# A change to a kernel

A Trainium2 kernel in Tile. Each change is traced through the code before it is run; then its result is given, and at the end why.

## The inputs

From the reference program:

~~~python
D_MODEL = 1024
BATCH = 1
SEQ = 512
DEPTH = 1
RET_HEADS = 4
RET_QK_DIM = 128
RET_V_DIM = 256
RET_CHUNK = 128
RET_QK_WIDTH = RET_HEADS * RET_QK_DIM
RET_V_WIDTH = RET_HEADS * RET_V_DIM
ROPE_BASE = 10000.0
SGU_GROUPS = 4
SGU_GROUP_DIM = 256
SGU_CHUNK = 128
SGU_WIDTH = SGU_GROUPS * SGU_GROUP_DIM
IN_WIDTHS = (RET_QK_WIDTH, RET_QK_WIDTH, RET_V_WIDTH, RET_V_WIDTH, SGU_WIDTH, SGU_WIDTH, D_MODEL, D_MODEL)
IN_WIDTH = 7168
IN_SPLITS = (512, 1024, 2048, 3072, 4096, 5120, 6144)
PEER_HEADS = 8
PEER_N_KEYS = 128
PEER_N_EXPERTS = PEER_N_KEYS * PEER_N_KEYS
PEER_KEY_DIM = 256
PEER_HALF = PEER_KEY_DIM // 2
PEER_TOPK = 16
PEER_TOKEN_BLOCK = 128
N_MOD = 6
EPS = 1e-6
_first_inputs = first_inputs
_narrow_inputs = first_inputs
DEPTH_2 = 2
CTX_LEN = 256
GRID_W = 64
BLOCK = 128
WINDOW = 128
NEG_INF = -1e30
H_A = 8
HKV_A = 2
G_A = H_A // HKV_A
HD_A = 64
SCALE_A = HD_A ** -0.5
H_B = 8
Q_LORA = 384
KV_LORA = 256
NOPE_B = 64
ROPE_B = 32
V_B = 64
W_C = 512
def setup_inputs(seed=0):
    out = dict(first_inputs(seed))
    for name, value in second_inputs(seed + 1).items():
        if name != "x":
            out[name + "_2"] = value
    return out
def setup_inputs(seed=0):
    import zlib
    import numpy as np
    out = dict(_drawn_inputs(seed))
    spreads = {}
    factors = {'c_2': 2.751,
     'ctx_2': 42.282,
     'c_ctx_2': 41.87,
     'b_mod_2': 8.0,
     'g_pre_2': 8.0,
     'g_post_2': 8.0,
     'sink_2': 8.0,
     'g_qa_2': 64.0,
     'w_qb_2': 37.139,
     'g_kva_2': 64.0,
     'w_kvb_2': 36.604,
     'conv_w_2': 2.753}
    for name, (base, spread) in spreads.items():
        noise = np.random.default_rng([zlib.crc32(name.encode()), seed]).standard_normal(out[name].shape)
        drawn = base * np.exp(spread * noise) if base else spread * noise
        out[name] = jnp.asarray(drawn.astype(out[name].dtype))
    for name, factor in factors.items():
        out[name] = (out[name] * factor).astype(out[name].dtype)
    return out
~~~

## The kernel

This version passes the check below. Parts that the changes do not touch are left out, as marked.

~~~python
from contextlib import ExitStack
from itertools import chain, cycle, repeat
import numpy as np
import concourse.bass as bass
import concourse.tile as tile
from concourse import mybir
F32 = mybir.dt.float32
F32R = mybir.dt.float32r
F16 = mybir.dt.float16
BF16 = mybir.dt.bfloat16
I32 = mybir.dt.int32
U32 = mybir.dt.uint32
AF = mybir.ActivationFunctionType
OP = mybir.AluOpType
AX = mybir.AxisListType
PSUM = bass.MemoryType.PSUM
R1, R2, R3, R4, R5 = 0.6, 0.7, 0.7, 0.38, 1.0
PC = 2
T = 512
TC = 256
TN = (2, 2, 3)
OE = ()
E3 = 1
NG = 4
R6 = 0.08
HP = 0
HF = 0
E4 = 0
ROWS = [(0, 0, 1, 16), (16, 1, 1, 8), (24, 2, 2, 8), (40, 4, 4, 4), (56, 8, 8, 1)]
HALVES = [(0, 256), (256, 512)]
TX = T + TC
D = 1024
EPS = 1e-6
GS = 32768.0
RS = 1024.0
SA = 64 ** -0.5
SB = 96 ** -0.5
class Kern:
    def __init__(self, tc, a, out, dbg):
        self.tc, self.nc, self.a, self.out, self.dbg = tc, tc.nc, a, out, dbg
        self.es = ExitStack()
# ... lines 42 to 44 left out
        self.ov = ("cs", 2)
    def pool(self, name, bufs=1, space=None, scope=None):
        kw = {} if space is None else {"space": space}
        return (scope or self.es).enter_context(self.tc.tile_pool(name=name, bufs=bufs, **kw))
    def load(self, dst, src):
        self.nc.sync.dma_start(dst, src)
    def store(self, dst, src):
        self.nc.scalar.dma_start(dst, src)
    def mm3(self, ps, lh, ll, rh, rl, first, last):
        mm = self.nc.tensor.matmul
        mm(ps, lh, rh, start=first, stop=False)
        mm(ps, lh, rl, start=False, stop=False)
        mm(ps, ll, rh, start=False, stop=last)
# ... lines 58 to 61 left out
    def fm(self, ps, w, c0, m, x, lo=0, hi=T):
        kc = w[0].shape[1]
        parts = HALVES if self.halves and hi - lo == T else [(lo, hi)]
        for a, b in parts:
            self.chain(ps[:, a - lo:b - lo], [(w[0][:, k, c0:c0 + m], w[1][:, k, c0:c0 + m], x[0][:, k, a:b], x[1][:, k, a:b])
                                              for k in range(kc)])
# ... lines 68 to 71 left out
    def split(self, hi, lo, x, psum=False, pool=True):
        nc = self.nc
        nc.scalar.copy(hi, x)
        eng = nc.vector if psum or not pool else nc.gpsimd
        eng.tensor_tensor(lo, x, hi.bitcast(F32), op=OP.subtract)
    def wload(self, ws, src, kc, n):
        pool, bufs, tag = ws[4] if len(ws) > 4 else (ws[0], ws[1], ws[3])
        c = kc // PC if kc % PC == 0 and tag in self.fine else kc
        raw = []
        for k in range(0, kc, c):
            r = pool.tile([128, c, n], F32, name="wr" + tag, tag="wr" + tag, bufs=bufs)
            self.load(r, src[:, k:k + c, :])
            raw.append(r)
        return raw
    def wsplit(self, ws, raw, kc, n):
# ... lines 87 to 89 left out
        for i, r in enumerate(raw):
            ks = slice(i * c, i * c + c)
            self.split(wh[:, ks, :], wl[:, ks, :], r, pool=ws[3] not in self.dve_lo)
        return wh, wl
    def wget(self, ws, src, kc, n):
        return self.wsplit(ws, self.wload(ws, src, kc, n), kc, n)
    def rsqrt(self, v, n, tag):
        nc, pool = self.nc, self.small
# ... lines 98 to 112 left out
        for k, src in enumerate(srcs):
# ... lines 114 to 122 left out
    def rstd_rows(self, x, kc, nt, sp, ps_fn, tags=(("sqa", 1), ("sq", 2))):
# ... lines 124 to 172 left out
    def build(self):
# ... lines 174 to 188 left out
        self.small = self.pool("small", 2)
# ... lines 190 to 194 left out
        self.ud = [dr.tile([128, T], F32, name="ud%d" % k) for k in range(8)]
        self.cd = [dr.tile([128, 6, 256], F32, name="cd%d" % l) for l in range(2)]
# ... lines 197 to 204 left out
    def first_mixer(self):
        nc, a, x, h = self.nc, self.a, self.x, self.h
        v_, split = self.v_, self.split
        with ExitStack() as s1:
# ... lines 209 to 219 left out
                return pm.tile([128, 512], F32, name="mm", tag="mm")
# ... lines 221 to 238 left out
            with ExitStack() as s0:
# ... lines 240 to 247 left out
                for k in range(8):
# ... lines 249 to 261 left out
                    for i, ps in enumerate(ps0):
                        w, cs = w0[i // 2] if i // 2 < len(w0) else None, slice(i % 2 * 128, i % 2 * 128 + 128)
# ... lines 264 to 267 left out
            with ExitStack() as s2:
                zp = self.pool("zp", scope=s2)
                z = (zp.tile([128, 8, T], F32R, name="zh"), zp.tile([128, 8, T], F32R, name="zl"))
                with ExitStack() as s3:
# ... lines 272 to 284 left out
                    def project(hd):
                        qk = []
                        w = next_w() if hd else None
                        for c in range(2):
# ... lines 289 to 292 left out
                            t2 = rp.tile([128, T], F32, name="t2", tag="ysq", bufs=1)
# ... lines 294 to 297 left out
                            qh = rp.tile([128, T], F32R, name="qh", tag="qh%d" % c, bufs=2)
                            ql = rp.tile([128, T], F32R, name="ql", tag="ql%d" % c, bufs=2)
# ... lines 300 to 311 left out
                    for hd in range(4):
# ... lines 313 to 316 left out
                        for j in range(4):
# ... lines 318 to 326 left out
                            for c in range(2):
                                cs = slice(c * 128, (c + 1) * 128)
# ... lines 329 to 464 left out
    def experts(self):
        nc, a, x, h = self.nc, self.a, self.x, self.h
        self.fine = ("",)
        with ExitStack() as s1:
# ... lines 469 to 472 left out
            cs = ExitStack()
# ... lines 474 to 506 left out
            for g in range(32):
                gt, ht = first if g == 0 else inputs(g)
                ops = []
                for q in range(4):
# ... lines 511 to 522 left out
                    if g < 31:
                        for c in range(8):
                            cs = slice(c * 128, (c + 1) * 128)
# ... lines 526 to 535 left out
            def last(lo, hi):
                for c in range(8):
                    cs = slice(c * 128, (c + 1) * 128)
# ... lines 539 to 568 left out
    def route(self, ws, pu, tick):
        nc, a, h = self.nc, self.a, self.h
        with ExitStack() as s1:
            ip = self.pool("ip", scope=s1)
            pr = self.pool("pr", 1, PSUM, s1)
# ... lines 574 to 583 left out
            with ExitStack() as s2:
# ... lines 585 to 587 left out
                for q in range(16):
# ... lines 589 to 593 left out
                    qf = rp.tile([128, T], F32, name="qf", tag="qf", bufs=2)
# ... lines 595 to 603 left out
            with ExitStack() as s2:
# ... lines 605 to 611 left out
                for n in range(4):
# ... lines 613 to 643 left out
                    src = []
                    for w_, (at, table, cmp) in enumerate(((pos, st16, OP.is_ge), (col, io16, OP.is_equal))):
# ... lines 646 to 650 left out
                        kt = rp.tile([128, 8, 16], F32, name="kt", tag="kt", bufs=8)
# ... lines 652 to 702 left out
        for lo, hi in HALVES:
# ... lines 704 to 729 left out
        for (lo, hi), r1 in zip(HALVES, r1s):
# ... lines 731 to 737 left out
    def win(self, ws, l, n):
        if not isinstance(ws, tuple):
            ws = next(ws)
        off = WOFF[l][n]
        k, w = WSHAPE[n]
        return self.wget(ws, self.a["w2"][off:off + 128 * k * w].rearrange("(p k n) -> p k n", p=128, k=k), k, w)
# ... lines 744 to 746 left out
        ps = mm()
        self.fm(ps[:, :tq], w, 0, 128, h, 0, tq)
        u = sp.tile([128, tq], F32, name="sz", tag=tag, bufs=bufs)
# ... lines 750 to 755 left out
    def gate_of(self, ws, l, b, j, pool, tag, bufs, mm, h, tq):
        w = self.win(ws, l, "g%d_%d" % (b, j))
        ps = mm()
        self.fm(ps[:, :tq], w, 0, 128, h, 0, tq)
        u = pool.tile([128, tq], F32, name="u", tag=tag, bufs=bufs)
        self.nc.scalar.activation(out=u, in_=ps[:, :tq], func=AF.Tanh, scale=0.5)
        return u
    def gates_of(self, ws, l, b, first, mt, yy, gp, mm, h, tq, done=0):
        nc = self.nc
        for j in range(4):
            us = []
            for i in (2 * j, 2 * j + 1):
                if i < done:
                    us.append(gp.tile([128, tq], F32, name="u", tag="u", bufs=3))
                    self.load(us[-1], self.ud[i])
                else:
                    us.append(self.gate_of(ws, l, b, i, gp, "u", 3 if done else 2, mm, h, tq))
                    yield
            w = self.win(ws, l, "wb%d_%d" % (b, j))
            for c in range(2):
                ps = mm()
                self.fm(ps[:, :tq], w, 128 * c, 128, (yy[:, 0], yy[:, 1]), 0, tq)
# ... lines 778 to 787 left out
    def lat_of(self, ws, l, names, g, sp, mm, st, h, tq, dst, raw, tags=(("sqa", 1), ("sq", 2))):
        nc, n = self.nc, len(names)
        for i, nm in enumerate(names):
            w = self.win(ws, l, nm)
            ps = mm()
            self.fm(ps[:, :tq], w, 0, 128, h, 0, tq)
            nc.scalar.copy(raw[i], ps[:, :tq])
            yield
        bps = self.rstd_rows(raw, n, tq // 128, sp, st, tags)
        for i in range(n):
            nc.vector.scalar_tensor_tensor(raw[i], raw[i], g[:, i:i + 1], bps, op0=OP.mult, op1=OP.mult)
            self.split(dst[0][:, i, :], dst[1][:, i, :], raw[i])
# ... lines 800 to 802 left out
    def conv_of(self, ws, l, sp, mm, h, tq, yy):
        nc = self.nc
        for j in range(4):
            cw = self.v_("conv_w_2")[:, 12 * l + 3 * j:12 * l + 3 * j + 3]
            def proj(n):
                w = self.win(ws, l, "%s%d" % (n, j))
                ps = mm()
                self.fm(ps[:, :tq], w, 0, 128, h, 0, tq)
                return ps[:, :tq]
            cs = sp.tile([128, tq], F32, name="cs", tag="cs", bufs=2)
            nc.scalar.copy(cs, proj("cc"))
# ... lines 814 to 817 left out
            nc.vector.tensor_tensor(z[:, 1:tq + 1], cs, proj("uc"), op=OP.mult)
            yield
            nc.vector.tensor_scalar(out=cs, in0=z[:, 0:tq], scalar1=cw[:, 0:1], scalar2=None, op0=OP.mult)
            nc.vector.scalar_tensor_tensor(cs, z[:, 1:tq + 1], cw[:, 1:2], cs, op0=OP.mult, op1=OP.add)
            nc.vector.scalar_tensor_tensor(cs, z[:, 2:tq + 2], cw[:, 2:3], cs, op0=OP.mult, op1=OP.add)
            nc.vector.tensor_tensor(cs, cs, proj("bc"), op=OP.mult)
            yield
            sz = self.silu2(ws, l, "zc%d" % j, sp, "sz", 2, mm, h, tq)
            nc.gpsimd.tensor_tensor(cs, cs, sz, op=OP.mult)
            self.split(yy[:, 0, j, :], yy[:, 1, j, :], cs)
            yield
    def soft(self, sp, ps, lo, hi, scale, sink, tp, pt, t0, slots, rs, es=None):
# ... lines 830 to 836 stand in the diff
        else:
            nc.vector.tensor_scalar(out=nb, in0=mx, scalar1=-scale, scalar2=sink, op0=OP.mult, op1=OP.min)
        p = sp.tile([128, w], F32, name="p", tag="p", bufs=2)
        nc.scalar.activation(out=p, in_=ps[:, lo:hi], func=AF.Exp, bias=nb, scale=scale, accum_out=rs)
        if sink is not None:
            nc.scalar.activation(out=es, in_=sink, func=AF.Exp, bias=nb, scale=-1.0)
        n = w // 128
        i = 0
        while i < n:
            j = i + 1
            while j < n and j < i + 3 and slots[j] == slots[j - 1] + 1:
                j += 1
            t = tp()
            for b in range(i, j):
                nc.tensor.transpose(t[:, (b - i) * 128:(b - i + 1) * 128], p[:, b * 128:(b + 1) * 128], self.ident)
            tv = t[:, :(j - i) * 128].rearrange("p (b q) -> p b q", q=128)
            s = slice(slots[i], slots[i] + j - i)
            self.split(pt[0][:, s, t0:t0 + 128], pt[1][:, s, t0:t0 + 128], tv, psum=True)
            i = j
    def weigh(self, sz, n0, rs, ps, es=None):
        qs = slice(n0 * 128, n0 * 128 + 256)
        nc, b = self.nc, ps()
        hl = [self.small.tile([128, 2, 2, 64], F16, name="rs%d" % i, tag="rsw%d" % i, bufs=1) for i in range(2)]
        r = rs[:, n0:n0 + 2, :]
        if es is not None:
            nc.vector.tensor_tensor(r, r, es[:, n0:n0 + 2, :], op=OP.add)
        nc.vector.reciprocal(r, r)
        r = r.rearrange("p n (e o) -> p n e o", o=1).to_broadcast([128, 2, 2, 64])
        nc.vector.tensor_scalar(out=hl[0], in0=r, scalar1=RS, scalar2=None, op0=OP.mult)
        nc.vector.scalar_tensor_tensor(hl[1], r, RS, hl[0], op0=OP.mult, op1=OP.subtract)
        for i in range(2):
            for k in range(2):
                nc.tensor.matmul(b[:, i * 128:(i + 1) * 128], hl[k][:, i].rearrange("p e c -> p (e c)"), self.identh, start=k == 0, stop=k == 1)
        nc.vector.scalar_tensor_tensor(sz[:, qs], b[:, :256], 1.0 / RS, sz[:, qs], op0=OP.mult, op1=OP.mult)
    def attend(self, sp, o, parts, v, pt, sz, r):
        nc = self.nc
        for i, (b, lo, hi) in enumerate(parts):
            for k in range(2):
                nc.tensor.matmul(o[:, lo:hi], v(b), pt[k][:, b, lo:hi], start=i == 0 and k == 0, stop=i == len(parts) - 1 and k == 1)
        t = sp.tile([128, 256], F32, name="ov", tag=self.ov[0], bufs=self.ov[1])
        nc.scalar.copy(t[r], o[64:128, :])
        nc.vector.tensor_tensor(t[r], t[r], o[0:64, :], op=OP.add)
        nc.gpsimd.tensor_tensor(sz[r], sz[r], t[r], op=OP.mult)
    def latent_attention(self, ws, l, sp, mm, sc, tp, pv, h, tq, kv, nk, kr, yy, bufs, pm, tick=lambda n: None):
        nc = self.nc
        nq, nb = tq // 128, nk // 128
        spans = [(0, T), (T, TX)] if nk == TX else [(0, nk)]
        ql = (sp.tile([128, 3, tq], F32R, name="qlh"), sp.tile([128, 3, tq], F32R, name="qll"))
        raw = [sp.tile([128, tq], F32, name="qlr", tag="qf", bufs=3) for _ in range(3)]
        self.lat(ws, l, ["qlb0", "qlb1", "qlb2"], self.v_("g_qa_2")[:, 3 * l:3 * l + 3], sp, pm, pm, h, tq, ql, raw,
                 tags=(("qh", bufs), ("p", 2)))
        v = sp.tile([128, nb, 8, 2, 64], F32R, name="v", tag="v", bufs=1)
        for j in range(2):
            w = self.win(ws, l, "vb%d" % j)
            for n in range(0, nb, 2):
                ps = pm()
                for i in range(2):
                    self.tm(ps[:, 256 * i:256 * i + 256], w, 0, 256, kv, (n + i) * 128)
                for i in range(2):
# ... lines 896 to 905 stand in the diff
            kn = sp.tile([128, nk], F32, name="kn", tag="kn")
            for lo, hi in spans:
                ps = mm()
                self.fm(ps[:, :hi - lo], w, 0, 128, kv, lo, hi)
                nc.scalar.copy(kn[:, lo:hi], ps[:, :hi - lo])
            return kn
        def nope(pr, mm=mm):
            w = self.win(ws, l, "qn%d" % pr)
# ... lines 914 to 930 stand in the diff
            if pr % 2:
                return
            w = self.win(ws, l, "qr%d" % (pr // 2))
            ps = mm()
            self.fm(ps[:, :tq], w, 0, 128, ql, 0, tq)
            rot[0] = sp.tile([128, tq], F32, name="q2", tag="q2", bufs=1)
# ... lines 937 to 943 stand in the diff
            for n in (n0, n0 + 1):
                qs = slice(n * 128, (n + 1) * 128)
                tick(R6)
                with ExitStack() as st:
                    ps = sc()
                    for lo, hi in spans:
                        self.mm3(ps[:, lo:hi], q[0][:, qs], q[1][:, qs], kt[0][:, lo:hi], kt[1][:, lo:hi], True, True)
                self.soft(sp, ps, 0, nk, SB, None, tp, pt, (n - n0) * 128, list(range(nb)), rs[:, n, e:e + 1])
            self.attend(sp, pv(), [(i, 0, 256) for i in range(nb)], lambda i: v[:, i, 2 * pr + e].rearrange("p i c -> p (i c)"), pt,
                        sz[:, n0 * 128:n0 * 128 + 256], slice(64 * e, 64 * e + 64))
# ... lines 954 to 961 stand in the diff
            if pr == 0:
                rope(0, pm)
                kn = keys(0, pm)
                ps = nope(0, pm)
# ... lines 966 to 972 stand in the diff
            for e in range(2):
                for n0 in range(0, nq, 2):
                    head(pr, e, n0, qs[e], sz, rs)
                    if pr < 3 and e == 0 and n0 == 0:
                        kn = keys(pr + 1)
                        rope(pr + 1)
                        nsz = self.silu2(ws, l, "zb%d" % (pr + 1), sp, "sza", bufs, mm, h, tq)
                if pr < 3:
# ... lines 981 to 987 stand in the diff
        self.nc.scalar.copy(t, src)
        ps = ps_fn()
# ... lines 990 to 1004 stand in the diff
            r = slice(64 * e, 64 * e + 64)
            for i in range(2):
                nc.scalar.copy(kz[e][0][64 * i:64 * i + 64, lo:hi], k[r])
            for i in range(2):
                eng[i].tensor_tensor(kz[e][1][64 * i:64 * i + 64, lo:hi], k[r], kz[e][0][r, lo:hi].bitcast(F32), op=OP.subtract)
    def pack_query(self, q, x, psum):
        nc = self.nc
        for e in range(2):
            r, o = slice(64 * e, 64 * e + 64), slice(64 - 64 * e, 128 - 64 * e)
            nc.scalar.copy(q[e][r], x[r])
            eng = nc.vector if psum or e else nc.gpsimd
            eng.tensor_tensor(q[e][o], x[r], q[e][r].bitcast(F32), op=OP.subtract)
    def window_attention(self, ws, l, sp, mm, sc, tp, pv, h, tq, kz, va, yy, bufs, tick=lambda n: None):
# ... lines 1018 to 1022 left out
        def query(j):
            w = self.win(ws, l, "qa%d" % j)
            ps = mm()
            self.fm(ps[:, :tq], w, 0, 128, h, 0, tq)
            q = (sp.tile([128, tq], F32R, name="aqh", tag="qh", bufs=bufs), sp.tile([128, tq], F32R, name="aql", tag="qlo", bufs=bufs))
            if loc:
                rf = sp.tile([128, T], F32, name="rf", tag="rf", bufs=1)
                self.rope_a(sp, ps, rf)
                self.pack_query(q, rf, False)
            else:
                self.pack_query(q, ps[:, :tq], True)
            return q
        def gate(j):
            return self.silu2(ws, l, "za%d" % j, sp, "sza", bufs, mm, h, tq)
        nq_, nsz = query(0), gate(0)
        tick(3)
        self.halves = False
        for j in range(4):
            q, sz = nq_, nsz
            rs = self.small.tile([128, 4, 2], F32, name="rs", tag="rs", bufs=2)
            es = self.small.tile([128, 4, 2], F32, name="es", tag="es", bufs=2)
            for e in range(2):
                sink = self.nsink[:, 8 * l + j + 4 * e:8 * l + j + 4 * e + 1]
                for n0 in range(0, nq, 2):
# ... lines 1047 to 1049 left out
                    for n in (n0, n0 + 1):
                        qs = slice(n * 128, (n + 1) * 128)
# ... lines 1052 to 1055 left out
                        if loc:
                            ks = slice(blocks[0] * 128, (blocks[-1] + 1) * 128)
                            for i in range(2):
                                mm_(ps[:, lo:T], q[e][:, qs], kz[e][i][:, ks], start=i == 0, stop=False)
# ... lines 1060 to 1062 left out
                        for i in range(2):
                            mm_(ps[:, off:off + TC], q[e][:, qs], kz[e][i][:, off:off + TC], start=i == 0, stop=i == 1)
                        tick(R5)
                        slots = blocks + [vo, vo + 1]
                        used.append(slots)
                        self.soft(sp, ps, lo, off + TC, SA, sink, tp, pt, (n - n0) * 128, slots, rs[:, n, e:e + 1], es[:, n, e:e + 1])
                    both = [b for b in used[0] if b in used[1]]
                    parts = [(b, 0, 256) for b in both]
                    parts += [(b, 0, 128) for b in used[0] if b not in both] + [(b, 128, 256) for b in used[1] if b not in both]
                    self.attend(sp, pv(), parts, lambda b: va[:, b, e].rearrange("p i c -> p (i c)"), pt,
                                sz[:, n0 * 128:n0 * 128 + 256], slice(64 * e, 64 * e + 64))
                    if e:
                        self.weigh(sz, n0, rs, tp, es)
                    if e == 0 and n0 == 0 and j < 3:
                        nq_, nsz = query(j + 1), gate(j + 1)
            self.split(yy[:, 0, j, :], yy[:, 1, j, :], sz)
    def merge(self, wo, l, w_, mt, ot, sp, mm, h, parts, x, st, then=None, tags=(("sqa", 1), ("sq", 2))):
        nc = self.nc
        g = self.gv[:, 8:16]
        nc.vector.tensor_tensor(g, self.mods[l][w_][:, 16:24], self.v_("g_post_2")[:, 8 * l:8 * l + 8], op=OP.mult)
        for lo, hi in parts:
            for k in range(8):
                nc.scalar.activation(out=h[0][:, k, lo:hi], in_=mt[:, k, lo:hi], func=AF.Copy, scale=0.25)
                nc.vector.scalar_tensor_tensor(h[1][:, k, lo:hi], mt[:, k, lo:hi], 0.25, h[0][:, k, lo:hi].bitcast(F32),
                                               op0=OP.mult, op1=OP.subtract)
        for lo, hi in parts:
            for k in range(8):
                w = wo(k)
                ps = mm()
                self.fm(ps[:, :hi - lo], w, 0, 128, h, lo, hi)
                nc.scalar.copy(ot[:, k, lo:hi], ps[:, :hi - lo])
# ... lines 1094 to 1100 left out
    def consts2(self, cst):
        nc, a = self.nc, self.a
        self.nsink = cst.tile([128, 16], F32, name="nsink")
        self.load(self.nsink, a["sink"].to_broadcast([128, 16]))
        nc.vector.tensor_scalar(out=self.nsink, in0=self.nsink, scalar1=-1.0, scalar2=None, op0=OP.mult)
    def context(self, ws, pu, tick):
        nc, a = self.nc, self.a
        with ExitStack() as s1:
# ... lines 1109 to 1112 left out
            def mm():
                tick(R4)
                return pu.tile([128, T], F32, name="cm", tag="u") if next(turn) else psc.tile([128, T], F32, name="cm", tag="m2")
            def sc():
                return psc.tile([128, T], F32, name="cs", tag="sc", bufs=2)
            def tp():
                return psc.tile([128, T], F32, name="ct", tag="tp", bufs=1)
            def pv():
                return psc.tile([128, T], F32, name="cv", tag="pv", bufs=1)[:, :256]
            cp = self.pool("cp", scope=s1)
            tick(E4)
            x = cp.tile([128, 8, TC], F32, name="cx")
            self.load(x, a["ctxT"])
            for l in range(2):
                h = (cp.tile([128, 8, TC], F32R, name="ch", tag="ch"), cp.tile([128, 8, TC], F32R, name="cl", tag="cl"))
# ... lines 1128 to 1130 left out
                with ExitStack() as s2:
                    np_ = self.pool("cn", scope=s2)
                    self.norm_mod(x, 0, TC, h, g, m[:, 0:8], np_, tp)
                with ExitStack() as s2:
                    sp = self.pool("csp", scope=s2)
                    kv = (sp.tile([128, 2, TC], F32R, name="ckh"), sp.tile([128, 2, TC], F32R, name="ckl"))
                    raw = sp.tile([128, 2, TC], F32, name="lr", tag="lr")
                    self.lat(ws, l, ["kvlb0", "kvlb1"], self.v_("g_kva_2")[:, 2 * l:2 * l + 2], sp, mm, tp, h, TC, kv,
                             [raw[:, i, :] for i in range(2)], tags=(("z", 1), ("sz", 2)))
                    self.store(self.cd[l][:, 0:2, :], raw)
# ... lines 1141 to 1149 stand in the diff
                    self.fm(ps[:, :TC], w, 0, 128, h, 0, TC)
                    nc.scalar.copy(ka, ps[:, :TC])
                    self.store(self.cd[l][:, 3, :], ka)
                    vf = sp.tile([128, 2, 128], F32, name="cvf")
                    w = self.win(ws, l, "va")
                    ps = mm()
                    self.fm(ps[:, :TC], w, 0, 128, h, 0, TC)
                    self.token_major(sp.tile([128, TC], F32, name="cvt", tag="cs", bufs=2), ps[:, :TC], tp, 2,
                                     lambda v: nc.scalar.copy(vf, v))
                    self.store(self.cd[l][:, 4, :], vf.rearrange("p n c -> p (n c)"))
                    if l == 1:
                        continue
                    mt = sp.tile([128, 8, TC], F32, name="cmt")
                    y = sp.tile([128, 2, 4, TC], F32R, name="cy", tag="cy")
                    self.conv(ws, l, sp, mm, h, TC, y)
                    self.gates(ws, l, 2, True, mt, y, sp, mm, h, TC)
                    y = sp.tile([128, 2, 4, TC], F32R, name="cy", tag="cy")
                    self.latent_attention(ws, l, sp, mm, sc, tp, pv, h, TC, kv, TC, kr, y, 1, mm)
                    self.gates(ws, l, 1, False, mt, y, sp, mm, h, TC)
                    kz = [[sp.tile([128, TC], F32R, name="ckz%d%d" % (i, k), tag="kt%d%d" % (i, k)) for k in range(2)] for i in range(2)]
                    self.pack_keys(kz, 0, TC, ka)
                    va = sp.tile([128, 2, 2, 2, 64], F32R, name="cv")
                    for n in range(2):
                        self.split(va[:, n, :, 0, :], va[:, n, :, 1, :], vf[:, n, :].rearrange("p (e c) -> p e c", e=2))
                    y = sp.tile([128, 2, 4, TC], F32R, name="cy", tag="cy")
                    self.window_attention(ws, l, sp, mm, sc, tp, pv, h, TC, kz, va, y, 1)
                    self.gates(ws, l, 0, False, mt, y, sp, mm, h, TC)
                    ot = sp.tile([128, 8, TC], F32, name="cot", tag="cy")
                    self.merge(lambda k: self.win(ws, l, "wo%d" % k), l, 1, mt, ot, sp, mm, h, [(0, TC)], x, tp, tags=(("z", 1), ("sz", 2)))
                    if "cl0" in self.dbg:
                        self.load(self.dbg["cl0"], x)
    def second(self):
# ... lines 1182 to 1185 left out
        ws = (self.pool("w2"), PC, 2, "")
        pmm, psc = self.pool("pmm", 1, PSUM), self.pool("psc", 1, PSUM)
        def bank(pool, tag, bufs, n=T):
            return lambda: pool.tile([128, n], F32, name=tag, tag=tag, bufs=bufs)
        mm, sc = bank(pmm, "mm", 1), bank(psc, "sc", 2, 1024)
        for l in range(2):
# ... lines 1192 to 1194 left out
            with ExitStack() as s1:
                lp = self.pool("lt", scope=s1)
                kv = (lp.tile([128, 2, TX], F32R, name="kvh"), lp.tile([128, 2, TX], F32R, name="kvl"))
# ... lines 1198 to 1202 left out
                with ExitStack() as s2:
# ... lines 1204 to 1210 left out
                    for _ in self.gates_of(chain([ws] * 2, repeat(w2)), l, 1, False, mt, yb, sp, gm, h, T, NG):
                        if len(wo) < 8:
                            wo.append(self.win(wp, l, "wo%d" % len(wo)))
# ... lines 1214 to 1232 left out
    def window_part(self, w2, l, mt, kv, mm, sc, bank, s2):
        nc, a, h = self.nc, self.a, self.h
        wg = (self.pool("wg", scope=s2), PC, 2, "g")
        ws = cycle([w2, w2, wg, wg])
        sp = self.pool("aa", scope=s2)
# ... lines 1238 to 1240 left out
        tp, gm, pvb = bank(pp, "tp", 1), bank(pp, "gm", 1), bank(pp, "pv", 1)
        turn = iter([gm, pvb, tp] * 100)
        def pv():
# ... lines 1244 to 1248 left out
        self.cosA = sp.tile([128, T], F32, name="cosA")
        self.load(self.cosA, a["cosA"])
        self.sinA = sp.tile([128, T], F32, name="sinA")
        self.load(self.sinA, a["sinA"])
# ... lines 1253 to 1258 left out
        kz = [[sp.tile([128, TX], F32R, name="kz%d%d" % (i, k)) for k in range(2)] for i in range(2)]
        va = sp.tile([128, 6, 2, 2, 64], F32R, name="va")
        def values(v, lo, psum):
            for n in range(v.shape[1]):
                self.split(va[:, lo + n, :, 0, :], va[:, lo + n, :, 1, :], v[:, n, :].rearrange("p (e c) -> p e c", e=2), psum=psum)
        cx = sp.tile([128, 2, TC], F32, name="cx", tag="rf", bufs=1)
        self.load(cx, self.cd[l][:, 3:5, :])
        self.pack_keys(kz, T, TX, cx[:, 0, :])
        values(cx[:, 1, :].rearrange("p (n c) -> p n c", n=2), 4, False)
        self.halves = True
        first = chain([mm, gm, pvb, tp], cycle([mm, gm]))
        def many():
            return next(first)()
        def rest():
            cx = gp.tile([128, 2, TC], F32, name="cl", tag="u", bufs=2)
            self.load(cx, self.cd[l][:, 0:2, :])
            self.split(kv[0][:, :, T:TX], kv[1][:, :, T:TX], cx)
            raw = [gp.tile([128, T], F32, name="klr", tag="cs", bufs=2) for _ in range(2)]
            yield from self.lat_of(ws, l, ["kvlb0", "kvlb1"], self.v_("g_kva_2")[:, 2 * l:2 * l + 2], gp, gm, gm, h, T,
                                   (kv[0][:, :, 0:T], kv[1][:, :, 0:T]), raw, tags=(("z", 1), ("sz", 2)))
# ... lines 1279 to 1289 left out
        w = self.win(ws, l, "ka")
        ps = many()
        self.fm(ps, w, 0, 128, h)
        rf = sp.tile([128, T], F32, name="rf", tag="rf", bufs=1)
        self.rope_a(sp, ps, rf)
        self.pack_keys(kz, 0, T, rf)
        w = self.win(ws, l, "va")
        ps = many()
        self.fm(ps, w, 0, 128, h)
        self.token_major(sp.tile([128, T], F32, name="vt", tag="t2", bufs=1), ps, sc, 4,
                         lambda v: values(v, 0, True))
        self.window_attention(ws, l, sp, many, sc, tp, pv, h, T, kz, va, ya, 2, tick)
# ... lines 1302 to 1305 left out
    def latent_part(self, ws, l, kv, yb, mm, sc, bank, s2):
        nc, a, h = self.nc, self.a, self.h
        sp = self.pool("bp", scope=s2)
        pp = self.pool("pl", 1, PSUM, s2)
        tp, pv = bank(pp, "tp", 2), bank(pp, "pv", 1, 256)
        turn = cycle([mm, sc])
        def pm():
            return next(turn)()[:, :T]
        self.dve_lo = ("",)
        self.cosB = sp.tile([128, T], F32, name="cosB")
        self.load(self.cosB, a["cosB"])
# ... lines 1317 to 1327 stand in the diff
                    self.store(self.ud[j], self.gate_of(ws, l, 1, j, sp, "qf", 3, mm, h, T))
                yield
        units, due = ahead(), [0.0]
        def tick(n):
            due[0] += n
            while due[0] >= 1:
                due[0] -= 1
                next(units, None)
        self.latent_attention(ws, l, sp, mm, sc, tp, pv, h, T, kv, TX, kr, yb, 2, pm, tick)
        for _ in units:
            pass
        self.dve_lo = ()
def body(tc, a, out, dbg):
    Kern(tc, a, out, dbg).build()
VN = [("norm1_g", 8), ("norm2_g", 8), ("final_g", 8), ("ret_gn_g", 8), ("b_ada", 48),
      ("b_mod_2", 48), ("g_pre_2", 16), ("g_post_2", 16), ("g_qa_2", 6), ("g_kva_2", 4), ("conv_w_2", 24)]
VOFF = {}
NV = 0
# ... lines 1346 to 1357 stand in the diff
        WSHAPE["%s%d" % (_n, _j)] = _s
for _b in range(3):
    for _j in range(4):
        WSHAPE["wb%d_%d" % (_b, _j)] = (4, 256)
    for _j in range(8):
        WSHAPE["g%d_%d" % (_b, _j)] = (8, 128)
for _j in range(8):
    WSHAPE["wo%d" % _j] = (8, 128)
WOFF = []
_o = 0
for _l in range(2):
    WOFF.append({})
    for _n, (_k, _w) in WSHAPE.items():
        WOFF[_l][_n] = _o
        _o += 128 * _k * _w
def second_weights(i, l):
    wi, wq, wk = i["w_in_2"][l], i["w_qb_2"][l], i["w_kvb_2"][l]
    wb, wo = i["w_branch_2"][l], i["w_o_2"][l]
    names = ["qa", "ka", "va", "za", "qlb", "kvlb", "krb", "zb", "bc", "cc", "uc", "zc", "ga", "gb", "gc"]
    sizes = [512, 128, 128, 512, 384, 256, 32, 512, 512, 512, 512, 512, 1024, 1024, 1024]
    off = dict(zip(names, np.cumsum([0] + sizes)[:-1]))
    def sec(n):
        return wi[:, off[n]:off[n] + sizes[names.index(n)]]
# ... lines 1381 to 1395 stand in the diff
        d["kn%d" % j] = w3[:, 2 * j:2 * j + 2, :64].reshape(256, 128)
        d["qn%d" % j] = q3[:, 2 * j:2 * j + 2, :64].reshape(384, 128)
        d["zb%d" % j] = sec("zb")[:, 128 * j:128 * j + 128]
        for n in ("cc", "uc", "bc", "zc"):
            d["%s%d" % (n, j)] = sec(n)[:, 128 * j:128 * j + 128]
        d["qa%d" % j] = np.concatenate([qa[:, j], qa[:, j + 4]], axis=1)
        d["za%d" % j] = np.concatenate([za[:, j], za[:, j + 4]], axis=1)
    d["ka"] = sec("ka")
    d["va"] = sec("va")
    wa = wb[0].reshape(8, 64, 1024)
    wa = np.stack([wa[:4], wa[4:]], axis=1).reshape(512, 1024)
    for b, (g, w) in enumerate((("ga", wa), ("gb", wb[1]), ("gc", wb[2]))):
        for j in range(8):
            d["g%d_%d" % (b, j)] = sec(g)[:, 128 * j:128 * j + 128]
# ... lines 1410 to 1413 left out
    return [d[n].reshape(k, 128, w).transpose(1, 0, 2).reshape(-1) for n, (k, w) in WSHAPE.items()]
def axial(rot):
    f = np.float32
    row = np.repeat(np.arange(8, dtype=f), 64)
    col = np.tile(np.arange(64, dtype=f), 8)
    ad = rot // 2
    inv = f(10000.0) ** (-np.arange(0, ad, 2, dtype=f) / f(ad))
    ang = np.concatenate([row[:, None] * inv, col[:, None] * inv], axis=-1)
    return np.cos(ang).T, np.sin(ang).T
def cols(v):
    return v.reshape(-1, 128).T
def rowsT(v, t):
    return v.T.reshape(8, 128, t).transpose(1, 0, 2)
def chunks(w, width):
    k, n = w.shape
    return w.reshape(k // 128, 128, n // width, width).transpose(2, 1, 0, 3).reshape(n // width, 128, (k // 128) * width)
def layout(inputs):
    f = np.float32
    a = {}
    i = {k: np.asarray(v) for k, v in inputs.items()}
    a["xT"] = rowsT(i["x"][0], T)
    a["c"] = i["c"]
    a["ident"] = np.eye(128, dtype=f)
    a["wada"] = i["w_ada"][0].T.reshape(48, 128, D)
    i["conv_w_2"] = i["conv_w_2"].reshape(2, 3, 4, 128).transpose(0, 2, 1, 3)
    a["vec"] = np.concatenate([cols(i[n]) for n, _ in VN], axis=1)
    wi = i["w_in"][0]
    o = dict(zip(("q", "k", "v", "g", "u", "sv", "ga", "gb"), (0, 512, 1024, 2048, 3072, 4096, 5120, 6144)))
    parts = []
    for h in range(4):
        vg = [wi[:, o["v"] + 256 * h:][:, :256], wi[:, o["g"] + 256 * h:][:, :256]]
        parts += [wi[:, o["q"] + 128 * h:][:, :128], wi[:, o["k"] + 128 * h:][:, :128]] + (vg if h else vg[::-1])
    for j in range(4):
        parts += [wi[:, o["ga"] + 256 * j:][:, :256], i["w_ret_out"][0][:, 256 * j:256 * j + 256]]
    parts += [wi[:, o["sv"]:][:, :1024], wi[:, o["u"]:][:, :1024]]
    for j in range(4):
        parts += [wi[:, o["gb"] + 256 * j:][:, :256], i["w_sgu_out"][0][:, 256 * j:256 * j + 256]]
    parts += [i["w_out"][0]]
    a["wA"] = chunks(np.concatenate(parts, axis=1), 256)
    pos = np.arange(T, dtype=f)
    inv = f(10000.0) ** (-np.arange(64, dtype=f) * f(2.0) / f(128))
    ang = (pos[:, None] * inv[None, :]).T
    c, s = np.cos(ang), np.sin(ang)
    a["cosr"] = np.concatenate([c, c], axis=0)
    a["sinr"] = np.concatenate([s, -s], axis=0)
    p, t = np.arange(128)[:, None], np.arange(T)[None, :]
    dec = []
    for h in range(4):
        lg = np.log(1.0 - 2.0 ** (-5.0 - h))
        dec.append(np.where(t >= p, np.exp(lg * np.maximum(t - p, 0)), 0.0) * 128 ** -0.5)
    a["decay"] = np.stack(dec)
    a["wq"] = chunks(i["peer_w_q"][0], 128)
    a["subT"] = i["peer_sub_keys"][0].reshape(16, 128, 128).transpose(2, 0, 1)
    a["iota"] = np.broadcast_to(np.arange(128, dtype=f), (128, 128))
    starts = np.concatenate([p0 + nj * np.arange(ni, dtype=f) for p0, _, ni, nj in ROWS])
    a["st16"] = np.broadcast_to(starts.astype(f), (128, 16, 16))
    a["io16"] = np.broadcast_to(np.arange(16, dtype=f), (128, 16, 16))
    a["eu"] = i["peer_u"][0].reshape(128, 128, 8, 128).transpose(1, 3, 2, 0).reshape(128, 128, D)
    a["ev"] = i["peer_v"][0].reshape(128, 128, D).transpose(1, 0, 2)
    a["sgu_b"] = i["sgu_b"].reshape(1, 512)
# ... lines 1474 to 1477 left out
    a["ctxT"] = rowsT(i["ctx_2"][0], TC)
    a["c2"] = i["c_2"]
    a["cc2"] = i["c_ctx_2"].reshape(1, D)
    a["sink"] = i["sink_2"].reshape(1, 16)
    a["wmod"] = i["w_mod_2"].transpose(0, 2, 1).reshape(2, 24, 128, D)
    a["w2"] = np.concatenate(second_weights(i, 0) + second_weights(i, 1))
    c, s = axial(64)
    a["cosA"] = np.concatenate([c] * 4, axis=0)
# ... lines 1486 to 1492 stand in the diff
    return {k: np.ascontiguousarray(v, dtype=f) for k, v in a.items()}
def kernel(**inputs):
    import concourse.bacc as bacc
    from concourse.bass_utils import run_bass_kernel_spmd
    arrays = layout(inputs)
    nc = bacc.Bacc("TRN2", target_bir_lowering=False, num_devices=1)
    a = {n: nc.dram_tensor(n, v.shape, mybir.dt.from_np(v.dtype), kind="ExternalInput").ap() for n, v in arrays.items()}
# ... lines 1500 to 1504 left out
    return np.ascontiguousarray(y.transpose(1, 0, 2).reshape(D, T).T.reshape(1, T, D))
~~~

## The check

Each version is built for the chip and then run in the instruction-level simulator with its race detector on. The run must end, and the outputs must be finite and agree with the reference within bounds. A version can fail by a data race, a semaphore race, a deadlock, NaN or inf, wrong values, a read of memory that it has not written, or a refusal by the build. The simulator fills memory that was never written with NaN and refuses most reads of bytes that still belong to an earlier tile. Tile gives a tile its slot at its first write; tiles of one tag take their slots in the order in which the code first writes them, while other ready work may be reordered; a deadlock over slots is found when the kernel is built.

## Change 1, to the kernel above

~~~diff
--- before.py
+++ after.py
@@ -830,7 +830,7 @@
         nc, sm_ = self.nc, self.small
         w = hi - lo
         mx = sm_.tile([128, 1], F32, name="mx", tag="mx", bufs=4)
-        nc.vector.tensor_reduce(out=mx, in_=ps[:, lo:hi], axis=AX.X, op=OP.max)
+        nc.vector.tensor_reduce(out=mx, in_=ps[:, lo:lo+64], axis=AX.X, op=OP.max)
         nb = sm_.tile([128, 1], F32, name="nb", tag="nb", bufs=4)
         if sink is None:
             nc.vector.tensor_scalar(out=nb, in0=mx, scalar1=-scale, scalar2=None, op0=OP.mult)
@@ -896,10 +896,9 @@
                     hs = slice(4 * j, 4 * j + 4)
                     self.split(v[:, n + i, hs, 0, :], v[:, n + i, hs, 1, :],
                                ps[:, 256 * i:256 * i + 256].rearrange("p (h c) -> p h c", h=4), psum=True)
-        kts = [[sp.tile([128, nk], F32R, name="kt%d%d" % (i, j), tag="kt%d%d" % (i, j)) for j in range(2)] for i in range(2)]
+        kts = [[sp.tile([96, nk], F32R, name="kt%d%d" % (i, j), tag="kt%d%d" % (i, j)) for j in range(2)] for i in range(2)]
         for i in range(2):
-            r = slice(64 - 64 * i, 128 - 64 * i)
-            self.split(kts[i][0][r], kts[i][1][r], kr[r], pool=False)
+            self.split(kts[i][0][64:96], kts[i][1][64:96], kr[64:96], pool=False)
         rot = [None]
         def keys(pr, mm=mm):
             w = self.win(ws, l, "kn%d" % pr)
@@ -914,17 +913,17 @@
             ps = mm()
             self.fm(ps[:, :tq], w, 0, 128, ql, 0, tq)
             return ps[:, :tq]
-        def stage(ps, pr, e):
-            qf = sp.tile([128, tq], F32, name="qf", tag="qf", bufs=3)
-            n, r, o = slice(64 * e, 64 * e + 64), slice(64 - 64 * e, 128 - 64 * e), 64 * (pr % 2)
-            nc.scalar.copy(qf[n], ps[n])
+        def stage(src, pr, e):
+            qf = sp.tile([96, tq], F32, name="qf", tag="qf", bufs=3)
+            nc.scalar.copy(qf[0:64], src)
+            r = 32 * (2 * (pr % 2) + e)
             if tq < T:
-                nc.scalar.copy(qf[r], rot[0][o:o + 64])
+                nc.scalar.copy(qf[64:96], rot[0][r:r + 32])
             else:
-                nc.gpsimd.tensor_copy(qf[r], rot[0][o:o + 64])
+                nc.gpsimd.tensor_copy(qf[64:96], rot[0][r:r + 32])
             return qf
         def query(qf):
-            q = [sp.tile([128, tq], F32R, name="q" + t, tag=t, bufs=bufs) for t in ("qh", "qlo")]
+            q = [sp.tile([96, tq], F32R, name="q" + t, tag=t, bufs=bufs) for t in ("qh", "qlo")]
             self.split(q[0], q[1], qf, pool=tq == T)
             return q
         def rope(pr, mm=mm):
@@ -937,7 +936,13 @@
             if tq < T:
                 nc.scalar.copy(rot[0], ps[:, :tq])
                 return
-            self.rope(sp.tile([128, T], F32, name="q3", tag="qf", bufs=3), ps, rot[0], self.cosB, self.sinB)
+            nc.vector.tensor_tensor(rot[0], ps, self.cosB, op=OP.mult)
+            w = self.win(ws, l, "sw%d" % (pr // 2))
+            ps = mm()
+            self.fm(ps, w, 0, 128, ql)
+            t = sp.tile([128, T], F32, name="q3", tag="qf", bufs=3)
+            nc.vector.tensor_tensor(t, ps, self.sinB, op=OP.mult)
+            nc.gpsimd.tensor_tensor(rot[0], rot[0], t, op=OP.add)
         def head(pr, e, n0, q, sz, rs):
             kt = kts[e]
             pt = [sp.tile([128, nb, 256], F32R, name="pt", tag="pt%d" % i, bufs=bufs) for i in range(2)]
@@ -954,8 +959,7 @@
             if e:
                 self.weigh(sz, n0, rs, pv if tq == T else tp)
         def key_split(kn, e):
-            r = slice(64 * e, 64 * e + 64)
-            self.split(kts[e][0][r], kts[e][1][r], kn[r], pool=e == 0)
+            self.split(kts[e][0][0:64], kts[e][1][0:64], kn[64 * e:64 * e + 64], pool=e == 0)
         for pr in range(4):
             if pr == 1 and tq == T:
                 self.dve_lo = ()
@@ -966,7 +970,7 @@
                 qs = [None, None]
                 for e in range(2):
                     key_split(kn, e)
-                    qs[e] = query(stage(ps, 0, e))
+                    qs[e] = query(stage(ps[64 * e:64 * e + 64], 0, e))
                 nsz = self.silu2(ws, l, "zb0", sp, "sza", bufs, pm, h, tq)
             sz = nsz
             rs = self.small.tile([128, 4, 2], F32, name="rs", tag="rs", bufs=2)
@@ -981,7 +985,7 @@
                     key_split(kn, e)
                     if e == 0:
                         ps = nope(pr + 1)
-                        qf = [stage(ps, pr + 1, i) for i in range(2)]
+                        qf = [stage(ps[64 * i:64 * i + 64], pr + 1, i) for i in range(2)]
                     qs[e] = query(qf[e])
             self.split(yy[:, 0, pr, :], yy[:, 1, pr, :], sz)
     def token_major(self, t, src, ps_fn, n, use):
@@ -990,15 +994,14 @@
         for i in range(n):
             self.nc.tensor.transpose(ps[:, i * 128:(i + 1) * 128], t[:, i * 128:(i + 1) * 128], self.ident)
         use(ps[:, :n * 128].rearrange("p (n c) -> p n c", n=n))
-    def rope(self, t2, ps, rf, cos, sin):
+    def rope_a(self, sp, ps, rf):
         nc = self.nc
-        nc.vector.tensor_tensor(rf, ps, cos, op=OP.mult)
+        t2 = sp.tile([128, T], F32, name="t2", tag="t2", bufs=1)
+        nc.vector.tensor_tensor(rf, ps, self.cosA, op=OP.mult)
         for r in range(0, 128, 32):
             o = r + 32 if r % 64 == 0 else r - 32
-            nc.vector.tensor_tensor(t2[r:r + 32], ps[o:o + 32], sin[o:o + 32], op=OP.mult)
+            nc.vector.tensor_tensor(t2[r:r + 32], ps[o:o + 32], self.sinA[o:o + 32], op=OP.mult)
         nc.gpsimd.tensor_tensor(rf, rf, t2, op=OP.add)
-    def rope_a(self, sp, ps, rf):
-        self.rope(sp.tile([128, T], F32, name="t2", tag="t2", bufs=1), ps, rf, self.cosA, self.sinA)
     def pack_keys(self, kz, lo, hi, k):
         nc, eng = self.nc, (self.nc.vector, self.nc.gpsimd)
         for e in range(2):
@@ -1141,9 +1144,9 @@
                     kr = sp.tile([128, TC], F32, name="ckr")
                     w = self.win(ws, l, "kr")
                     ps = mm()
-                    self.fm(ps[:, :TC], w, 0, 128, h, 0, TC)
-                    nc.scalar.copy(kr, ps[:, :TC])
-                    self.store(self.cd[l][:, 2, :], kr)
+                    self.fm(ps[:32, :TC], w, 0, 32, h, 0, TC)
+                    nc.scalar.copy(kr[64:96], ps[0:32, :TC])
+                    self.store(self.cd[l][64:96, 2, :], kr[64:96])
                     ka = sp.tile([128, TC], F32, name="cka")
                     w = self.win(ws, l, "ka")
                     ps = mm()
@@ -1317,11 +1320,14 @@
         self.sinB = sp.tile([128, T], F32, name="sinB")
         self.load(self.sinB, a["sinB"])
         kr = sp.tile([128, TX], F32, name="kr", tag="kn")
-        self.load(kr[:, T:TX], self.cd[l][:, 2, :])
+        self.load(kr[64:96, T:TX], self.cd[l][64:96, 2, :])
         w = self.win(ws, l, "kr")
         ps = pm()
-        self.fm(ps, w, 0, 128, h)
-        self.rope(sp.tile([128, T], F32, name="krt", tag="q2", bufs=1), ps, kr[:, :T], self.cosB, self.sinB)
+        self.fm(ps[:64], w, 0, 64, h)
+        t2 = sp.tile([128, T], F32, name="krt", tag="q2", bufs=1)
+        nc.vector.tensor_tensor(kr[64:96, :T], ps[0:32], self.cosB[0:32], op=OP.mult)
+        nc.vector.tensor_tensor(t2[64:96], ps[32:64], self.sinB[32:64], op=OP.mult)
+        nc.vector.tensor_tensor(kr[64:96, :T], kr[64:96, :T], t2[64:96], op=OP.add)
         def ahead():
             for j in range(NG):
                 with self.tc.high_priority(HF):
@@ -1346,12 +1352,13 @@
 for _n, _w in VN:
     VOFF[_n] = (NV, _w)
     NV += _w
-WSHAPE = {"kvlb0": (8, 128), "kvlb1": (8, 128), "kr": (8, 128), "ka": (8, 128), "va": (8, 128)}
+WSHAPE = {"kvlb0": (8, 128), "kvlb1": (8, 128), "kr": (8, 64), "ka": (8, 128), "va": (8, 128)}
 for _j in range(3):
     WSHAPE["qlb%d" % _j] = (8, 128)
 for _j in range(2):
     WSHAPE["vb%d" % _j] = (2, 256)
     WSHAPE["qr%d" % _j] = (3, 128)
+    WSHAPE["sw%d" % _j] = (3, 128)
 for _j in range(4):
     for _n, _s in (("qn", (3, 128)), ("kn", (2, 128)), ("zb", (8, 128)), ("za", (8, 128)), ("qa", (8, 128)),
                    ("cc", (8, 128)), ("uc", (8, 128)), ("bc", (8, 128)), ("zc", (8, 128))):
@@ -1381,15 +1388,16 @@
     d = {}
     for j in range(2):
         d["kvlb%d" % j] = sec("kvlb")[:, 128 * j:128 * j + 128]
-    kr, none = np.split(sec("krb"), 2, axis=1), np.zeros((1024, 16), wi.dtype)
-    d["kr"] = np.concatenate([none, kr[0], none, kr[1], kr[0], none, kr[1], none], axis=1)
+    kr = sec("krb")
+    d["kr"] = np.concatenate([kr, kr[:, 16:], kr[:, :16]], axis=1)
     w3 = wk.reshape(256, 8, 128)
     for j in range(3):
         d["qlb%d" % j] = sec("qlb")[:, 128 * j:128 * j + 128]
     q3 = wq.reshape(384, 8, 96)
     for j in range(2):
         d["vb%d" % j] = w3[:, 4 * j:4 * j + 4, 64:].reshape(256, 256)
-        d["qr%d" % j] = q3[:, 4 * j:4 * j + 4, 64:].reshape(384, 2, 2, 2, 16).transpose(0, 1, 3, 2, 4).reshape(384, 128)
+        d["qr%d" % j] = q3[:, 4 * j:4 * j + 4, 64:].reshape(384, 128)
+        d["sw%d" % j] = np.concatenate([q3[:, 4 * j:4 * j + 4, 80:], q3[:, 4 * j:4 * j + 4, 64:80]], axis=2).reshape(384, 128)
     qa = sec("qa").reshape(1024, 8, 64)
     za = sec("za").reshape(1024, 8, 64)
     for j in range(4):
@@ -1486,7 +1494,7 @@
     a["sinA"] = np.concatenate([s, -s, s, -s], axis=0)
     c, s = axial(32)
     a["cosB"] = np.concatenate([c] * 8, axis=0)
-    a["sinB"] = np.concatenate([s, s, -s, -s] * 2, axis=0)
+    a["sinB"] = np.concatenate([-s, s] * 4, axis=0)
     r = np.arange(128)
     q, k = r[:, None], r[None, :]
     a["bmask"] = np.stack([np.where(k >= q, 0.0, -1e30), np.where(k <= q, 0.0, -1e30)], axis=1)
~~~

### Trace

1. The hunks, in order.
- `soft`: `mx` is reduced over `ps[:, lo:lo+64]` instead of `ps[:, lo:hi]`; touches `mx`, `nb`, `p`, `rs`, `es`.
- `kts`: [96, nk]; the rope key goes to rows 64:96 from `kr[64:96]`.
- `stage`, `query`: `qf`, `qh`, `qlo` become [96, tq]; nope part in rows 0:64, rope part in rows 64:96 from `rot[0][r:r + 32]`.
- `rope` in `latent_attention`: second projection with weight `sw`, a second `mm()`, tile `q3` on tag `qf`.
- `key_split`: writes rows 0:64 from `kn[64e:64e+64]`.
- Two `stage` calls pass `ps[64e:64e+64]`.
- `rope` folded into `rope_a`.
- Context `kr`: 32 columns, rows 64:96 stored to `cd[l]`.
- `latent_part` `kr`: rows 64:96 loaded; three DVE ops, `t2` on tag `q2`.
- `WSHAPE`: `kr` (8, 64), new `sw0`, `sw1`; host weights `kr`, `qr`, `sw`; table `sinB`.

2. Rope arithmetic of the key. `d["kr"]` holds columns [k1 k2 k2 k1], 16 each. `sinB` is [-s, s] four times, so rows 32:64 hold [-s, s]; `cosB[0:32]` is [c, c]. Then `kr[64:96]` = [k1c − k2s, k2c + k1s]. The old code gave `rf` = x1·c + x2·sin[o] with o in rows 32:64, which held −s, and x2·c + x1·s for the other half. The signs agree.

3. Rope of the query. `qr` holds 4 heads × 32; `sw` holds [q2, q1] per head; times [-s, s] this gives the rotation of step 2. Row offset r = 32·(2·(pr%2)+e): pr 0 gives 0, 32; pr 1 gives 64, 96; pr 2 uses `qr1` and 0, 32; pr 3 gives 64, 96. Head 2pr+e matches each time. The score contracts 96 rows, in line with `SB = 96 ** -0.5`.

4. Are unwritten rows read? `kr` rows 64:96: the context copy writes them, the store and the load move only those rows of `cd[l][:, 2, :]`, and the DVE writes columns :T. The other printed readers of `cd` use indices 0:2 and 3:5. `kts` rows 64:96 are written once, rows 0:64 by `key_split` before each head; `qf` is fully written by `stage`. No printed read meets an unwritten byte.

5. Are the operands legal? The Trainium skill, "VectorE: DVE Perf Modes", says the back end refuses two SBUF inputs with different start partitions. `kr[64:96]` with `t2[64:96]`, and `kr[64:96]` with `kts[i][0][64:96]`, start together. The products with `cosB`, `sinB` take one PSUM and one SBUF input, both at the same start. In `key_split` for e = 1 the DVE reads `kn[64:128]` and `kts[1][0][0:64]`: starts 64 and 0, both SBUF. Does the build refuse it? The same page describes the hang for this form, which Tile guards with a wait. In the passing `pack_keys`, inputs are `k[r]` and `kz[e][0][r, lo:hi]`, equal starts, so it gives no evidence. The kernel is built through `bacc.Bacc("TRN2", target_bir_lowering=False`; whether the NCC_IBIR297 check runs on that path is not shown. A refusal stays possible, not established.

6. Slots. With `mm` at one buffer, `ps` of `qr` is read by the `cosB` product, then the slot passes to the `sw` projection; the release depends only on that read. Tag `qf` has 3 slots. At pr 1, e 0, n0 0: `q3` is allocated and freed after the GpSimd add; then two `qf` tiles follow, the first freed by `query` at once, the second after e = 1. At most three are live with a `gate_of` tile, whose release is a store. At pr 0 `pm` alternates between `mm` and `sc`, and one extra call shifts the turn only; `nope`'s `ps` is consumed by both `stage` calls. `t2` on `q2` is freed by the add before `rot[0]` is first written. No cycle appears.

7. The reduce in `soft`. The lines are `nb = -scale·mx` and `activation(out=p, in_=ps[:, lo:hi], func=AF.Exp, bias=nb, scale=scale, accum_out=rs)`. With the full maximum every exponent is at most 0. Now `mx` covers 64 of 256 columns (context), 64 of 768 (latent attention), and 64 of the window span. The exponent for column k is scale·(s_k − mx64), which can be positive. Softmax is shift-invariant, so the question is overflow: fp32 `exp` overflows near 88.7.

8. Size of latent scores. `g_qa_2` and `g_kva_2` are multiplied by 64, `w_qb_2` by 37.1, `w_kvb_2` by 36.6. `lat_of` normalises each latent and multiplies by g, so query and nope key each grow by about 64·37 ≈ 2370 and 64·36.6 ≈ 2340; their product grows by about 5.5·10^6. The base draws are not printed. Even if the base scaled scores spread by only 10^-3, the spread becomes thousands. Among 256 columns the row maximum lies outside the first 64 with chance about 3/4, among 768 about 11/12; the gap is a fraction of the spread, far above 89. Over 8 heads × 256 context rows, overflow in some row is as good as certain. Then `p` holds inf, `rs` is inf, the transpose carries inf, and `split` computes `lo = x − hi` = inf − inf = NaN in `pt[1]`. `attend` accumulates it into `o`, then `sz`, `yy`, `mt` and `x`.

9. Window attention, masked columns. `bmask[0]` keeps k ≥ q and puts −1e30 elsewhere, the pattern of the previous block. The lines that place blocks and masks (1052 to 1062) are left out. If `lo` starts at that block, rows q ≥ 64 see only masked columns, `mx` ≈ −1e30, and −scale·mx ≈ 1.25e29. The `op1=OP.min` with `nsink` caps `nb` at −sink, so the exponent is SA·s − sink: finite unless scores exceed about 89 + sink. This path may or may not overflow; latent attention has `sink` None and no such cap.

10. A smaller loss besides: in `weigh`, `RS`·(1/rs) is written as F16, and a large finite `rs` underflows it. That gives wrong values only, behind the NaN of step 8.

11. Weighing. The relayout to 96 rows is consistent in values, writes and slots. A build refusal at `key_split` for e = 1 would come first but rests on unshown builder behaviour. The overflow in `soft` depends on no schedule and is first met in the context's `latent_attention` at l = 0. The forecast is inf from the `Exp`, turning to NaN in `split`, and reaching the output.

Verdict before the run: it produces NaN or inf (chance of passing: 5 in 100).

### Result

The version produced NaN or inf.

~~~text
NonfiniteError: dt.float32@cs_13126_set:[[512, 128], [1, 256]]_acted has 389 nonfinite elements, 1.1871337890625%
~~~

## Trying a fix

Steps 7 and 8 found this: `cs` is the context score tile, 128 rows of 512 read over 256 columns, and 389 of 32768 results of `Exp` are 1.187 percent. The maximum in `soft` must cover `lo:hi`, the columns exponentiated.

~~~diff
--- before.py
+++ after.py
@@ -831,5 +831,5 @@
         w = hi - lo
         mx = sm_.tile([128, 1], F32, name="mx", tag="mx", bufs=4)
-        nc.vector.tensor_reduce(out=mx, in_=ps[:, lo:lo+64], axis=AX.X, op=OP.max)
+        nc.vector.tensor_reduce(out=mx, in_=ps[:, lo:hi], axis=AX.X, op=OP.max)
         nb = sm_.tile([128, 1], F32, name="nb", tag="nb", bufs=4)
         if sink is None:
~~~

With `mx` over `lo:hi`, every exponent in `p` is at most about 0, so `Exp` cannot overflow and `rs` is at least about 1 without a sink. No tile or slot is added. The 96-row relayout held in steps 2, 3, 4 and 6. The build accepted `key_split`, whose DVE inputs start at rows 64 and 0, so that refusal is ruled out here. The small remaining risk is the rest of the relayout, not yet compared with the reference. Chance of passing: 93 in 100.

The patched version passed the check.

The run confirms that restoring `in_=ps[:, lo:hi]` is enough, and that the 96-row relayout agrees with the reference within bounds; the patched version was not run on a chip. The patch cures the fault and gives up the 64-column reduce, itself the fault, and nothing else of the change. `soft` is shared by latent and window attention, so no second place needs mending. Reading `cs` as the result of `Exp` rests on the `_acted` suffix. The name does not separate the context's latent attention from its window attention, which is handed the same `sc`; the order of the code and the sink's cap make the latent one likely. Both call `soft`, so the cause is the same.

## Why change 1 failed

The rule: the shift in `nb` must keep the exponent of every column that the `Exp` reads below the overflow limit, and must not be so far below that a row's sum vanishes. The maximum over all of those columns, scaled and lowered at most by the sink's `min`, does this whatever the scores; a maximum over some of them, with no sink's `min` to cap `nb`, does it only where the others exceed it by little. Before the change both lines read `ps[:, lo:hi]`, so no exponent exceeded 0 by more than rounding.

A chip would be harmed too, since the overflow depends on no schedule (not run). The Trainium skill, "ScalarE: Activation LUTs", says out-of-range inputs may be clamped, so the chip's result could be inf or a saturated wrong value.

The trace in hindsight. The forecast was right. Steps 7 and 8 decided it and hold. The run stopped at the nonfinite activation result, before the NaN that step 8 expected from `split`.

Step 5's doubt about `key_split` for e = 1 is settled for this build path: the version was built and reached the simulator with those lines, and the patched version passed with them. That says nothing about the chip.

Step 8 guessed the unprinted base spread; the message confirms nonfinite results, though not the size of the spread. Step 9 rested on left-out mask lines and was likely not reached. It is wrong that all of lines 1052 to 1062 are left out: lines 1056 to 1059 are printed, and they show that for `loc` the columns from `lo` hold the keys from `blocks[0]` on. The choice of `blocks` and the masks remain left out. Step 10's F16 underflow follows from the same reduce and goes with it, since the full maximum bounds `rs`.

The pass also bears out steps 2 to 4, on the rope arithmetic and the written rows, which the first run stopped too early to test in full. That no slot deadlock arises, as step 6 says, was already shown when the first version was built.

To carry over. When a change narrows the range of a softmax's max reduction, compare it with the range that the `Exp` reads. Then estimate from the input scale factors whether scale times the gap to the true row maximum can pass about 88.7.
